# Hybrid-attention transformer block with four attention branches and a squared-ReLU MLP

A Trainium2 kernel in Tile, and a series of changes to it. Each change is traced through the code, then its result is given.

The kernel keeps 512 rows of `x` in SBUF as four row tiles, transposes them into high and low F32R halves, and forms each projection from three TensorE products per step (`mm3`). For each branch B, A, C and D it projects, normalises and transposes queries and keys, and then `attention` runs four heads per row tile: scores in an `s` bank, minimum and `Exp` in `ng`, transposes through `t`, value products in `o`. The loop emits `attention(m, i - 1)` behind the projection of row tile i, and `out_proj` adds the branch outputs to `x_sb` two branches at a time. The MLP then builds 32 tiles `u` and accumulates the down projection in four PSUM banks per half. Eight PSUM banks are divided by `PB` into tags `acc`, `o`, `s` and `t`; Tile's semaphores and the slot counts order all engines.

## The inputs

The reference program's inputs, by name, type and shape:

~~~text
x: float32 [1, 512, 1024]
attn_norm_g: float32 [1, 1024]
w_in: float32 [1, 1024, 2464]
moba_q_g: float32 [1, 64]
moba_k_g: float32 [1, 64]
mla_qlat_g: float32 [1, 256]
mla_kvlat_g: float32 [1, 128]
mla_w_uq: float32 [1, 256, 384]
mla_w_ukv: float32 [1, 128, 512]
mla_q_g: float32 [1, 96]
mla_k_g: float32 [1, 96]
dil_q_g: float32 [1, 64]
dil_k_g: float32 [1, 64]
swa_q_g: float32 [1, 64]
swa_k_g: float32 [1, 64]
swa_sinks: float32 [1, 4]
group_out_g: float32 [1, 4, 256]
w_o: float32 [1, 1024, 1024]
mlp_norm_g: float32 [1, 1024]
w_up: float32 [1, 1024, 4096]
w_down: float32 [1, 4096, 1024]
~~~

## The kernel

This version passes the check below.

~~~python
import math
import numpy as np
import concourse.bacc as bacc
import concourse.bass as bass
import concourse.tile as tile
from concourse import mybir
from concourse._compat import with_exitstack
from concourse.bass_utils import run_bass_kernel_spmd
from concourse.masks import make_identity
F32 = mybir.dt.float32
F32R = mybir.dt.float32r
ALU = mybir.AluOpType
AF = mybir.ActivationFunctionType
AX = mybir.AxisListType
PSUM = bass.MemoryType.PSUM
P = 128
S = 512
NT = S // P
DM = 1024
KC = DM // P
DFF = 4 * DM
FC = DFF // P
HD = 64
EPS = 1e-6
BIG = 3e38
NEG = -1e30
SLOPES = np.exp2(-8.0 * np.arange(1, 13, dtype=np.float32).reshape(4, 3) / 12).astype(np.float32)
SL = {"A": [float(v) for v in SLOPES[:, 0]],
      "C": [float(v) for v in SLOPES[:, 1]],
      "D": [float(v) for v in SLOPES[:, 2]]}
GROUPS = {
    "B": [(768, 416)],
    "A": [(0, 512)],
    "V": [(512, 256), (1696, 256)],
    "C": [(1184, 512)],
    "D": [(1952, 512)],
}
MIX_INDEX = {"A": 0, "B": 1, "C": 2, "D": 3}
def shape_tables():
    d = np.arange(P)[:, None] + 384 - np.arange(512)[None, :]
    dist = np.where(d >= 0, -d.astype(np.float32), NEG).astype(np.float32)
    mask = np.where(d >= 0, 0.0, NEG).astype(np.float32)
    mult = ((d >= 0) & (d <= 128)).astype(int) + ((d >= 0) & (d % 4 == 0)) + ((d >= 0) & (d % 16 == 0))
    lnc = np.where(mult > 0, np.log(np.maximum(mult, 1)), NEG).astype(np.float32)
    d2 = d[:, 256:]
    win = np.where((d2 >= 0) & (d2 < 128), -d2.astype(np.float32), NEG).astype(np.float32)
    inv = (1.0 / (10000.0 ** (np.arange(0, 32, 2, dtype=np.float32) / np.float32(32)))).astype(np.float32)
    ang = np.arange(S, dtype=np.float32)[:, None] * inv[None, :]
    c, s = np.cos(ang).astype(np.float32), np.sin(ang).astype(np.float32)
    rope = np.concatenate([c, c, -s, s], axis=1)
    rope = rope.reshape(NT, P, 64).transpose(1, 0, 2).reshape(P, NT * 64)
    inv_slope = np.ones((P, 16), np.float32)
    inv_slope[:, 0:4] = 1.0 / SLOPES[:, 0]
    for g in range(2):
        for kv in range(2):
            inv_slope[:, 8 + g * 2 + kv] = 1.0 / SLOPES[kv * 2 + g, 2]
    return np.ascontiguousarray(
        np.concatenate([dist, mask, lnc, win, rope, inv_slope], axis=1).astype(np.float32))
TAB_W = 512 * 3 + 256 + 256 + 16
@with_exitstack
def hybrid_kernel(ctx, tc, x, attn_norm_g, w_in, moba_q_g, moba_k_g, mla_qlat_g, mla_kvlat_g,
                  mla_w_uq, mla_w_ukv, mla_q_g, mla_k_g, dil_q_g, dil_k_g, swa_q_g, swa_k_g,
                  swa_sinks, group_out_g, w_o, mlp_norm_g, w_up, w_down, tables, out):
    nc = tc.nc
    const = ctx.enter_context(tc.tile_pool(name="const", bufs=1))
    big = ctx.enter_context(tc.tile_pool(name="big", bufs=1))
    wp = ctx.enter_context(tc.tile_pool(name="wp", bufs=1))
    sm = ctx.enter_context(tc.tile_pool(name="sm", bufs=4))
    ps = ctx.enter_context(tc.tile_pool(name="ps", bufs=1, space=PSUM))
    WB = 8
    PB = {"acc": 3, "o": 1, "s": 2, "t": 2}
    def bank(tag):
        return ps.tile([P, 512], F32, tag=tag, name="ps_" + tag, bufs=PB[tag])
    nc.scalar.preload_act_table_set("natural_log_exp_and_others")
    ident = const.tile([P, P], F32, name="ident")
    make_identity(nc, ident)
    x_sb = [big.tile([P, DM], F32, name=f"x{i}") for i in range(NT)]
    for i in range(NT):
        for hf in range(2):
            nc.sync.dma_start(out=x_sb[i][:, hf * 512:(hf + 1) * 512],
                              in_=x[0, i * P:(i + 1) * P, hf * 512:(hf + 1) * 512])
    NG = 35
    gall = const.tile([NG, P], F32, name="gall")
    nc.vector.memset(gall, 0.0)
    nc.scalar.dma_start(out=gall[0:8], in_=attn_norm_g.rearrange("o (k p) -> (o k) p", p=P))
    nc.scalar.dma_start(out=gall[8:16], in_=mlp_norm_g.rearrange("o (k p) -> (o k) p", p=P))
    nc.scalar.dma_start(out=gall[16:24], in_=group_out_g.rearrange("o g (k p) -> (o g k) p", p=P))
    nc.gpsimd.dma_start(out=gall[24:26], in_=mla_qlat_g.rearrange("o (k p) -> (o k) p", p=P))
    nc.gpsimd.dma_start(out=gall[26:27], in_=mla_kvlat_g)
    for r, g in enumerate((moba_q_g, moba_k_g, dil_q_g, dil_k_g, swa_q_g, swa_k_g)):
        for hf in range(2):
            (nc.scalar if hf else nc.gpsimd).dma_start(out=gall[27 + r:28 + r, hf * 64:hf * 64 + 64], in_=g)
    nc.gpsimd.dma_start(out=gall[33:34, 0:96], in_=mla_q_g)
    nc.gpsimd.dma_start(out=gall[34:35, 0:96], in_=mla_k_g)
    tabs = const.tile([P, TAB_W], F32, name="tabs")
    nc.gpsimd.dma_start(out=tabs, in_=tables)
    t_dist, t_mask, t_lnc = tabs[:, 0:512], tabs[:, 512:1024], tabs[:, 1024:1536]
    t_win = tabs[:, 1536:1792]
    t_rope = tabs[:, 1792:2048].rearrange("p (t c) -> p t c", c=64)
    t_isl = tabs[:, 2048:2064]
    rgain = const.tile([P, 4, 32], F32, name="rgain")
    for r, g in enumerate((mla_q_g, mla_k_g)):
        nc.gpsimd.dma_start(out=rgain[:, 2 * r, :], in_=g[0:1, 64:96].to_broadcast([P, 32]))
        nc.gpsimd.dma_start(out=rgain[:, 2 * r + 1, 0:16], in_=g[0:1, 80:96].to_broadcast([P, 16]))
        nc.gpsimd.dma_start(out=rgain[:, 2 * r + 1, 16:32], in_=g[0:1, 64:80].to_broadcast([P, 16]))
    sink = const.tile([P, 4], F32, name="sink")
    nc.gpsimd.dma_start(out=sink, in_=swa_sinks[0:1, :].to_broadcast([P, 4]))
    nsink = const.tile([P, 4], F32, name="nsink")
    nc.vector.tensor_scalar(nsink, sink, -1.0, None, op0=ALU.mult)
    gps = bank("t")
    nc.tensor.transpose(gps[:, 0:NG], gall, ident[0:NG, 0:NG])
    gcol = const.tile([P, NG], F32, name="gcol")
    nc.vector.tensor_copy(gcol, gps[:, 0:NG])
    gqk = const.tile([P, 4], F32, name="gqk")
    GQ = {"A": 0, "C": 1, "D": 2}
    for n, c in GQ.items():
        nc.vector.scalar_tensor_tensor(gqk[:, c:c + 1], gcol[:, 27 + 2 * c:28 + 2 * c], HD ** -0.5,
                                       gcol[:, 28 + 2 * c:29 + 2 * c], op0=ALU.mult, op1=ALU.mult)
    nc.vector.scalar_tensor_tensor(gqk[0:64, 3:4], gcol[0:64, 33:34], 96 ** -0.5, gcol[0:64, 34:35],
                                   op0=ALU.mult, op1=ALU.mult)
    nc.vector.memset(gqk[64:96, 3:4], 96 ** -0.5)
    ropet = const.tile([P, 4, NT, 32], F32, name="ropet")
    for r in range(4):
        nc.gpsimd.tensor_tensor(ropet[:, r], t_rope[:, :, 32 * (r % 2):32 * (r % 2) + 32],
                                rgain[:, r, None, :].to_broadcast([P, NT, 32]), op=ALU.mult)
    tabC = const.tile([P, 4, 512], F32, name="tabC")
    for h in range(4):
        nc.vector.scalar_tensor_tensor(tabC[:, h], t_dist, SL["C"][h], t_lnc, op0=ALU.mult, op1=ALU.add)
    def split(dst_h, dst_l, src, scale=None, src2=None, eng="a"):
        if scale is None:
            if eng == "a":
                nc.scalar.activation(dst_h, src, AF.Copy)
            else:
                nc.vector.tensor_copy(dst_h, src)
            nc.vector.tensor_tensor(dst_l, src, dst_h.bitcast(F32), op=ALU.subtract)
        else:
            nc.scalar.activation(dst_h, src, AF.Copy, scale=scale)
            nc.vector.scalar_tensor_tensor(dst_l, src, scale, dst_h.bitcast(F32),
                                           op0=ALU.mult, op1=ALU.subtract)
    def mm3(o, lh, ll, rh, rl, first, last):
        nc.tensor.matmul(o, lh, rh, start=first, stop=False)
        nc.tensor.matmul(o, lh, rl, start=False, stop=False)
        nc.tensor.matmul(o, ll, rh, start=False, stop=last)
    def load_w(pieces, rows, scale):
        raw = wp.tile([P, 512], F32, tag="wraw", name="wraw", bufs=3)
        o = 0
        for ap, w in pieces:
            nc.sync.dma_start(out=raw[:, o:o + w], in_=ap)
            o += w
        hi = wp.tile([P, 512], F32R, tag="whi", name="whi", bufs=WB)
        lo = wp.tile([P, 512], F32R, tag="wlo", name="wlo", bufs=WB)
        split(hi[:, 0:o], lo[:, 0:o], raw[:, 0:o], scale)
        return hi, lo
    def rstd(ss, n, cnt, post=None):
        m = sm.tile([P, 8], F32, tag="rs_m", name="rs_m")
        y = sm.tile([P, 8], F32, tag="rs_y", name="rs_y")
        t = sm.tile([P, 8], F32, tag="rs_t", name="rs_t")
        r = sm.tile([P, 8], F32, tag="rs_r", name="rs_r", bufs=6)
        m, y, t, rr = m[:, 0:n], y[:, 0:n], t[:, 0:n], r[:, 0:n]
        if isinstance(cnt, (list, tuple)):
            for a, b, c in cnt:
                nc.vector.tensor_scalar(m[:, a:b], ss[:, a:b], 1.0 / c, EPS, op0=ALU.mult, op1=ALU.add)
        else:
            nc.vector.tensor_scalar(m, ss, 1.0 / cnt, EPS, op0=ALU.mult, op1=ALU.add)
        nc.scalar.activation(y, m, AF.Ln)
        nc.scalar.activation(y, y, AF.Exp, scale=-0.5)
        nc.vector.tensor_tensor(t, y, y, op=ALU.mult)
        nc.vector.tensor_tensor(t, t, m, op=ALU.mult)
        nc.vector.tensor_scalar(t, t, -0.5, 1.5, op0=ALU.mult, op1=ALU.add)
        nc.vector.tensor_tensor(rr, y, t, op=ALU.mult)
        if post is not None:
            nc.vector.tensor_tensor(rr, rr, post, op=ALU.mult)
        return rr
    xTh = [big.tile([P, 4, S], F32R, tag=f"xTh{a}", name=f"xTh{a}") for a in range(2)]
    xTl = [big.tile([P, 4, S], F32R, tag=f"xTl{a}", name=f"xTl{a}") for a in range(2)]
    ss_x = const.tile([P, NT], F32, name="ss_x")
    def transposed(src, i, dh, dl, a):
        t = bank("t")
        for b in range(4):
            nc.tensor.transpose(t[:, b * P:(b + 1) * P], src[:, b * P:(b + 1) * P], ident)
        tv = t.rearrange("p (b c) -> p b c", c=P)
        split(dh[a][:, :, i * P:(i + 1) * P], dl[a][:, :, i * P:(i + 1) * P], tv)
    with tc.tile_pool(name="attn", bufs=1) as ap:
        def sumsq(src, dst):
            two = sm.tile([P, 2], F32, tag="two", name="two")
            for a in range(2):
                junk = ap.tile([P, 512], F32, tag="sq", name="junk", bufs=2)
                nc.scalar.activation(junk, src[:, a * 512:(a + 1) * 512], AF.Square, accum_out=two[:, a:a + 1])
            nc.vector.tensor_tensor(dst, two[:, 0:1], two[:, 1:2], op=ALU.add)
        for i in range(NT):
            for a in range(2):
                transposed(x_sb[i][:, a * 512:(a + 1) * 512], i, xTh, xTl, a)
        for i in range(NT):
            sumsq(x_sb[i], ss_x[:, i:i + 1])
        rx = const.tile([P, NT], F32, name="rx")
        nc.vector.tensor_copy(rx, rstd(ss_x, NT, DM))
        def width(g):
            return sum(w for _, w in GROUPS[g])
        def load_group(g):
            return [load_w([(w_in[0, k * P:(k + 1) * P, o:o + w], w) for o, w in GROUPS[g]],
                           P, gcol[:, k:k + 1]) for k in range(KC)]
        def in_mm(acc, wts, k, i, n):
            mm3(acc[:, 0:n], xTh[k // 4][:, k % 4, i * P:(i + 1) * P], xTl[k // 4][:, k % 4, i * P:(i + 1) * P],
                wts[k][0][:, 0:n], wts[k][1][:, 0:n], k == 0, k == KC - 1)
        def in_tile(g, wts, i):
            acc = bank("acc")
            for k in range(KC):
                in_mm(acc, wts, k, i, width(g))
            return acc
        KT, QT, V = {}, {}, {}
        def key_tiles(m):
            ts = [ap.tile([P, 2, 2, S], F32R, tag="kT", name=f"kT{m}{c}", bufs=3) for c in range(2 if m == "B" else 1)]
            if m == "B":
                KT[m] = [[t[0:96, hl] for t in ts] for hl in range(2)]
            else:
                KT[m] = [ts[0][:, hl, 0:1 if m == "D" else 2] for hl in range(2)]
        for m in "AC":
            V[m] = ap.tile([P, NT, 4, 64], F32, name=f"v{m}")
        V["D"] = ap.tile([P, NT, 2, 64], F32, name="vD")
        V["B"] = ap.tile([P, NT, 4, 64], F32, name="vB")
        def rep(r, a, n, w):
            return r[:, a:a + n].unsqueeze(2).to_broadcast([P, n, w])
        def qk_consume(m):
            def f(i, acc):
                nk = 2 if m == "D" else 4
                w = (4 + nk) * 64
                raw = ap.tile([P, 512], F32, tag="raw", name="raw", bufs=2)
                nc.scalar.activation(raw[:, 0:w], acc[:, 0:w], AF.Copy, scale=rx[:, i:i + 1])
                if m == "D":
                    nc.scalar.activation(V["D"][:, i].rearrange("p a b -> p (a b)"), acc[:, 384:512], AF.Copy,
                                         scale=rx[:, i:i + 1])
                sq = ap.tile([P, 512], F32, tag="sq", name="sq", bufs=2)
                nc.gpsimd.tensor_tensor(sq[:, 0:w], raw[:, 0:w], raw[:, 0:w], op=ALU.mult)
                ss = sm.tile([P, 8], F32, tag="ss", name="ss")
                nc.vector.tensor_reduce(ss[:, 0:4 + nk], sq[:, 0:w].rearrange("p (h d) -> p h d", d=64),
                                        op=ALU.add, axis=AX.X)
                nrm = ap.tile([P, 512], F32, tag="nrm", name="nrm", bufs=2)
                if m == "D":
                    ss2 = sm.tile([P, 8], F32, tag="ss2", name="ss2")
                    nc.vector.tensor_copy(ss2[:, 0:4].rearrange("p (g v) -> p g v", v=2),
                                          ss[:, 0:4].rearrange("p (v g) -> p g v", g=2))
                    nc.vector.tensor_copy(ss2[:, 4:6], ss[:, 4:6])
                    r = rstd(ss2[:, 0:6], 6, HD, t_isl[:, 8:14])
                    nc.gpsimd.tensor_tensor(
                        nrm[:, 0:256].rearrange("p (g v d) -> p g v d", g=2, v=2),
                        raw[:, 0:256].rearrange("p (v g d) -> p g v d", v=2, g=2),
                        r[:, 0:4].rearrange("p (g v) -> p g v", v=2).unsqueeze(3).to_broadcast([P, 2, 2, 64]),
                        op=ALU.mult)
                    nc.gpsimd.tensor_tensor(nrm[:, 256:384].rearrange("p (h d) -> p h d", d=64),
                                            raw[:, 256:384].rearrange("p (h d) -> p h d", d=64),
                                            rep(r, 4, 2, 64), op=ALU.mult)
                else:
                    r = rstd(ss[:, 0:8], 8, HD, t_isl[:, 0:8] if m == "A" else None)
                    nc.gpsimd.tensor_tensor(nrm.rearrange("p (h d) -> p h d", d=64),
                                            raw.rearrange("p (h d) -> p h d", d=64),
                                            rep(r, 0, 8, 64), op=ALU.mult)
                t = bank("t")
                for b in range(2 + nk // 2):
                    nc.tensor.transpose(t[:, b * P:(b + 1) * P], nrm[:, b * P:(b + 1) * P], ident)
                qh = ap.tile([P, 2, P], F32R, tag="qh", name="qh" + m, bufs=3)
                ql = ap.tile([P, 2, P], F32R, tag="ql", name="ql" + m, bufs=3)
                split(qh, ql, t[:, 0:256].rearrange("p (b c) -> p b c", c=P), gqk[:, GQ[m]:GQ[m] + 1])
                kv = t[:, 256:256 + nk * 64].rearrange("p (b c) -> p b c", c=P)
                sl = slice(i * P, (i + 1) * P)
                split(KT[m][0][:, :, sl], KT[m][1][:, :, sl], kv)
                QT[m, i] = (qh, ql)
            return f
        def v_consume(i, acc):
            for m, o in (("A", 0), ("C", 256)):
                nc.scalar.activation(V[m][:, i].rearrange("p a b -> p (a b)"), acc[:, o:o + 256], AF.Copy,
                                     scale=rx[:, i:i + 1])
        wuq, wukv = [], None
        def load_mla_w():
            nonlocal wukv
            for c in range(2):
                wuq.append(load_w([(mla_w_uq[0, c * P:(c + 1) * P, :], 384)], P, gcol[:, 24 + c:25 + c]))
            wukv = load_w([(mla_w_ukv[0], 512)], P, gcol[:, 26:27])
        def rope(dst, src, tab, i, nh, tmp):
            tcn, ts = ropet[:, tab, i], ropet[:, tab + 1, i]
            bc = lambda a: a.unsqueeze(1).to_broadcast([P, nh, a.shape[-1]])
            nc.gpsimd.tensor_tensor(tmp[:, :, 0:16], src[:, :, 16:32], bc(ts[:, 0:16]), op=ALU.mult)
            nc.gpsimd.tensor_tensor(tmp[:, :, 16:32], src[:, :, 0:16], bc(ts[:, 16:32]), op=ALU.mult)
            nc.gpsimd.tensor_tensor(dst, src, bc(tcn), op=ALU.mult)
            nc.gpsimd.tensor_tensor(dst, dst, tmp, op=ALU.add)
        def b_consume(i, acc):
            lat = ap.tile([P, 512], F32, tag="raw", name="lat", bufs=2)
            nc.scalar.activation(lat[:, 0:416], acc[:, 0:416], AF.Copy, scale=rx[:, i:i + 1])
            sq = ap.tile([P, 512], F32, tag="sq", name="sqb", bufs=2)
            nc.gpsimd.tensor_tensor(sq[:, 0:416], lat[:, 0:416], lat[:, 0:416], op=ALU.mult)
            ss = sm.tile([P, 8], F32, tag="ss", name="ssb")
            for c, (a, b) in enumerate(((0, 256), (256, 384), (384, 416))):
                nc.vector.tensor_reduce(ss[:, c:c + 1], sq[:, a:b], op=ALU.add, axis=AX.X)
            r = rstd(ss[:, 0:2], 2, [(0, 1, 256), (1, 2, 128)])
            nrm = ap.tile([P, 512], F32, tag="nrm", name="nrmb", bufs=2)
            nc.scalar.activation(nrm[:, 0:256], lat[:, 0:256], AF.Copy, scale=r[:, 0:1])
            nc.scalar.activation(nrm[:, 256:384], lat[:, 256:384], AF.Copy, scale=r[:, 1:2])
            t = bank("t")
            for b in range(3):
                nc.tensor.transpose(t[:, b * P:(b + 1) * P], nrm[:, b * P:(b + 1) * P], ident)
            lh = ap.tile([P, 384], F32R, tag="lath", name="lath", bufs=1)
            ll = ap.tile([P, 384], F32R, tag="latl", name="latl", bufs=1)
            split(lh, ll, t[:, 0:384])
            qp, kp = bank("s"), bank("s")
            for c in range(2):
                mm3(qp[:, 0:384], lh[:, c * P:(c + 1) * P], ll[:, c * P:(c + 1) * P],
                    wuq[c][0][:, 0:384], wuq[c][1][:, 0:384], c == 0, c == 1)
            mm3(kp, lh[:, 256:384], ll[:, 256:384], wukv[0], wukv[1], True, True)
            q = ap.tile([P, 512], F32, tag="raw", name="bq", bufs=2)[:, 0:384].rearrange("p (h d) -> p h d", d=96)
            kn = ap.tile([P, 4, 64], F32, tag="bkn", name="bkn", bufs=1)
            nc.scalar.activation(q.rearrange("p h d -> p (h d)"), qp[:, 0:384], AF.Copy)
            kpv = kp.rearrange("p (h d) -> p h d", d=128)
            nc.vector.tensor_copy(kn, kpv[:, :, 0:64])
            nc.scalar.activation(V["B"][:, i], kpv[:, :, 64:128], AF.Copy)
            q2 = ap.tile([P, 512], F32, tag="sq", name="bq2", bufs=2)[:, 0:384].rearrange("p (h d) -> p h d", d=96)
            k2 = ap.tile([P, 512], F32, tag="sq", name="bk2", bufs=2)[:, 0:256].rearrange("p (h d) -> p h d", d=64)
            nc.gpsimd.tensor_tensor(q2, q, q, op=ALU.mult)
            nc.gpsimd.tensor_tensor(k2, kn, kn, op=ALU.mult)
            ssq = sm.tile([P, 8], F32, tag="ss", name="ssq")
            nc.vector.tensor_reduce(ssq[:, 0:4], q2, op=ALU.add, axis=AX.X)
            nc.vector.tensor_reduce(ssq[:, 4:8], k2, op=ALU.add, axis=AX.X)
            nc.vector.tensor_scalar(ssq[:, 4:8], ssq[:, 4:8], ss[:, 2:3], None, op0=ALU.add)
            r2 = rstd(ssq, 8, 96)
            qn = ap.tile([P, 512], F32, tag="nrm", name="bqn", bufs=2)[:, 0:384].rearrange("p (h d) -> p h d", d=96)
            kc = ap.tile([P, 512], F32, tag="nrm", name="bkc", bufs=2)[:, 0:384].rearrange("p (h d) -> p h d", d=96)
            tmp = ap.tile([P, 4, 32], F32, tag="btmp", name="btmp", bufs=1)
            krt = ap.tile([P, 1, 64], F32, tag="bkr", name="bkr", bufs=1)
            nc.gpsimd.tensor_tensor(q, q, rep(r2, 0, 4, 96), op=ALU.mult)
            rope(qn[:, :, 64:96], q[:, :, 64:96], 0, i, 4, tmp)
            rope(krt[:, :, 0:32], lat[:, 384:416].unsqueeze(1), 2, i, 1, krt[:, :, 32:64])
            nc.gpsimd.tensor_tensor(kc[:, :, 0:64], kn, rep(r2, 4, 4, 64), op=ALU.mult)
            nc.gpsimd.tensor_tensor(kc[:, :, 64:96], krt[:, :, 0:32].to_broadcast([P, 4, 32]),
                                    rep(r2, 4, 4, 32), op=ALU.mult)
            nc.scalar.activation(qn[:, :, 0:64], q[:, :, 0:64], AF.Copy)
            tq, tk = bank("t"), bank("t")
            for h in range(4):
                nc.tensor.transpose(tq[0:96, h * P:(h + 1) * P], qn[:, h], ident)
            for h in range(4):
                nc.tensor.transpose(tk[0:96, h * P:(h + 1) * P], kc[:, h], ident)
            qh = ap.tile([96, 4, P], F32R, tag="qhB", name="qhB", bufs=2)
            ql = ap.tile([96, 4, P], F32R, tag="qlB", name="qlB", bufs=2)
            split(qh, ql, tq[0:96].rearrange("p (h c) -> p h c", c=P), gqk[0:96, 3:4])
            sl = slice(i * P, (i + 1) * P)
            for c in range(2):
                split(KT["B"][0][c][:, :, sl], KT["B"][1][c][:, :, sl],
                      tk[0:96, c * 256:(c + 1) * 256].rearrange("p (h c) -> p h c", c=P))
            QT["B", i] = (qh, ql)
        mixT = {}
        def attention(m, i):
            qh, ql = QT[m, i]
            k0 = max(0, i - 1) * P if m == "D" else 0
            n = (i + 1) * P - k0
            negm = sm.tile([P, 4], F32, tag="negm", name="negm")
            l = sm.tile([P, 4], F32, tag="l", name="l")
            o = bank("o")
            for h in range(4):
                if m == "B":
                    qs = (slice(0, 96), h)
                    kk = [t[h // 2][:, h % 2, k0:k0 + n] for t in KT[m]]
                elif m == "D":
                    qs = (slice(64 * (h // 2), 64 * (h // 2) + 64), h % 2)
                    kk = [t[qs[0], 0, k0:k0 + n] for t in KT[m]]
                else:
                    qs = (slice(64 * (h % 2), 64 * (h % 2) + 64), h // 2)
                    kk = [t[qs[0], qs[1], k0:k0 + n] for t in KT[m]]
                s = bank("s")
                mm3(s[:, 0:n], qh[qs[0], qs[1]], ql[qs[0], qs[1]], kk[0], kk[1], True, True)
                if m == "A":
                    tab, sc = t_dist[:, 512 - n:512], SL["A"][h]
                elif m == "B":
                    tab, sc = t_mask[:, 512 - n:512], 1.0
                elif m == "C":
                    tab, sc = tabC[:, h, 512 - n:512], 1.0
                else:
                    tab, sc = t_win[:, 256 - n:256], SL["D"][h]
                ng = ap.tile([P, 512], F32, tag="ng", name="ng", bufs=3)
                nc.vector.tensor_tensor_reduce(ng[:, 0:n], s[:, 0:n], tab, -sc,
                                               nsink[:, h:h + 1] if m == "D" else BIG,
                                               ALU.add, ALU.min, negm[:, h:h + 1])
                p = ng
                nc.scalar.activation(p[:, 0:n], ng[:, 0:n], AF.Exp, bias=negm[:, h:h + 1], scale=-1.0,
                                     accum_out=l[:, h:h + 1])
                t = bank("t")
                for j in range(n // P):
                    nc.tensor.transpose(t[:, j * P:(j + 1) * P], p[:, j * P:(j + 1) * P], ident)
                pT = ap.tile([P, 512], F32, tag="pT", name="pT", bufs=2)
                if h % 2:
                    nc.scalar.activation(pT[:, 0:n], t[:, 0:n], AF.Copy)
                else:
                    nc.vector.tensor_copy(pT[:, 0:n], t[:, 0:n])
                nb = n // P
                for j in range(nb):
                    nc.tensor.matmul(o[:, h * 64:(h + 1) * 64], pT[:, j * P:(j + 1) * P],
                                     V[m][:, k0 // P + j, h // 2 if m == "D" else h],
                                     start=(j == 0), stop=(j == nb - 1))
            if m == "D":
                e = sm.tile([P, 4], F32, tag="e", name="e")
                nc.vector.tensor_tensor(e, sink, negm, op=ALU.add)
                nc.scalar.activation(e, e, AF.Exp)
                nc.vector.tensor_tensor(l, l, e, op=ALU.add)
            rl = sm.tile([P, 4], F32, tag="rl", name="rl")
            nc.vector.reciprocal(rl, l)
            osb = ap.tile([P, 4, 64], F32, tag="osb", name="osb", bufs=2)
            nc.vector.tensor_tensor(osb, o[:, 0:256].rearrange("p (h d) -> p h d", d=64),
                                    rep(rl, 0, 4, 64), op=ALU.mult)
            of = osb.rearrange("p h d -> p (h d)")
            sq = ap.tile([P, 512], F32, tag="sq", name="osq", bufs=2)[:, 0:256]
            ss = sm.tile([P, 8], F32, tag="sso", name="sso")
            nc.scalar.activation(sq, of, AF.Square, accum_out=ss[:, 0:1])
            r = rstd(ss[:, 0:1], 1, 256)
            on = ap.tile([P, 256], F32, tag="on", name="on", bufs=2)
            nc.scalar.activation(on, of, AF.Copy, scale=r)
            t = bank("t")
            for b in range(2):
                nc.tensor.transpose(t[:, b * P:(b + 1) * P], on[:, b * P:(b + 1) * P], ident)
            sl = slice(i * P, (i + 1) * P)
            split(mixT[m][0][:, :, sl], mixT[m][1][:, :, sl], t[:, 0:256].rearrange("p (b c) -> p b c", c=P))
        def mix_tiles(m):
            mixT[m] = [ap.tile([P, 2, S], F32R, tag="mix" + c, name=f"mix{m}{c}", bufs=2) for c in "hl"]
        def out_proj(ms, done=None):
            for hf in range(2):
                wts = []
                for m in ms:
                    for b in range(2):
                        c = MIX_INDEX[m] * 2 + b
                        wts.append((m, b, load_w([(w_o[0, c * P:(c + 1) * P, hf * 512:(hf + 1) * 512], 512)], P,
                                                 gcol[:, 16 + c:17 + c])))
                for i in range(NT):
                    acc = bank("acc")
                    for q, (m, b, w) in enumerate(wts):
                        sl = slice(i * P, (i + 1) * P)
                        mm3(acc, mixT[m][0][:, b, sl], mixT[m][1][:, b, sl], w[0], w[1], q == 0, q == len(wts) - 1)
                    xs = x_sb[i][:, hf * 512:(hf + 1) * 512]
                    nc.vector.tensor_tensor(xs, acc, xs, op=ALU.add)
                    if done and hf == 1:
                        done(i)
        key_tiles("B")
        mix_tiles("B")
        wb = load_group("B")
        load_mla_w()
        accs = [bank("o")] + [bank("acc") for _ in range(3)]
        for k in range(KC):
            for i in range(NT):
                in_mm(accs[i], wb, k, i, width("B"))
        wv = None
        for i in range(NT):
            b_consume(i, accs[i])
            if wv is None:
                wv = load_group("V")
            v_consume(i, in_tile("V", wv, i))
            if i:
                attention("B", i - 1)
        attention("B", NT - 1)
        for m in "ACD":
            key_tiles(m)
            mix_tiles(m)
            wts = load_group(m)
            for i in range(NT):
                qk_consume(m)(i, in_tile(m, wts, i))
                if i:
                    attention(m, i - 1)
            attention(m, NT - 1)
            if m == "A":
                out_proj("BA")
        x1h = [big.tile([P, 4, S], F32R, tag=f"xTh{a}", name=f"x1h{a}") for a in range(2)]
        x1l = [big.tile([P, 4, S], F32R, tag=f"xTl{a}", name=f"x1l{a}") for a in range(2)]
        def x1_done(i):
            ss = sm.tile([P, 8], F32, tag="sso", name="ssx1")
            sumsq(x_sb[i], ss[:, 0:1])
            r = rstd(ss[:, 0:1], 1, DM)
            for a in range(2):
                xn = ap.tile([P, 512], F32, tag="nrm", name="x1n", bufs=2)
                nc.scalar.activation(xn, x_sb[i][:, a * 512:(a + 1) * 512], AF.Copy, scale=r)
                transposed(xn, i, x1h, x1l, a)
        out_proj("CD", x1_done)
    with tc.tile_pool(name="mlp", bufs=1) as mp:
        u = [mp.tile([P, S], F32, name=f"u{f}") for f in range(FC)]
        for G in range(DFF // 512):
            wts = [load_w([(w_up[0, k * P:(k + 1) * P, G * 512:(G + 1) * 512], 512)], P, gcol[:, 8 + k:9 + k])
                   for k in range(KC)]
            for b in range(4):
                acc = bank("acc")
                for k in range(KC):
                    wh, wl = (w[:, b * P:(b + 1) * P] for w in wts[k])
                    mm3(acc, wh, wl, x1h[k // 4][:, k % 4], x1l[k // 4][:, k % 4], k == 0, k == KC - 1)
                rl = mp.tile([P, S], F32, tag="relu", name="relu", bufs=2)
                nc.scalar.activation(rl, acc, AF.Relu)
                nc.gpsimd.tensor_tensor(u[G * 4 + b], rl, rl, op=ALU.mult)
        for hf in range(2):
            accs = [bank("acc") for _ in range(3)] + [bank("o")]
            for f in range(FC):
                uh = mp.tile([P, S], F32R, tag="uh", name="uh", bufs=3)
                ul = mp.tile([P, S], F32R, tag="ul", name="ul", bufs=3)
                split(uh, ul, u[f], eng="v")
                wh, wl = load_w([(w_down[0, f * P:(f + 1) * P, hf * 512:(hf + 1) * 512], 512)], P, None)
                for i in range(NT):
                    sl = slice(i * P, (i + 1) * P)
                    mm3(accs[i], uh[:, sl], ul[:, sl], wh, wl, f == 0, f == FC - 1)
            for i in range(NT):
                ot = mp.tile([P, 512], F32, tag="ot", name="ot", bufs=3)
                nc.vector.tensor_tensor(ot, accs[i], x_sb[i][:, hf * 512:(hf + 1) * 512], op=ALU.add)
                nc.sync.dma_start(out=out[0, i * P:(i + 1) * P, hf * 512:(hf + 1) * 512], in_=ot)
NAMES = ("x", "attn_norm_g", "w_in", "moba_q_g", "moba_k_g", "mla_qlat_g", "mla_kvlat_g", "mla_w_uq",
         "mla_w_ukv", "mla_q_g", "mla_k_g", "dil_q_g", "dil_k_g", "swa_q_g", "swa_k_g", "swa_sinks",
         "group_out_g", "w_o", "mlp_norm_g", "w_up", "w_down")
def kernel(**inputs):
    arrays = {n: np.ascontiguousarray(np.asarray(inputs[n])) for n in NAMES}
    arrays["tables"] = shape_tables()
    nc = bacc.Bacc("TRN2", target_bir_lowering=False, num_devices=1)
    args = {}
    feed = {}
    for n, a in arrays.items():
        args[n] = nc.dram_tensor(f"in_{n}_dram", a.shape, mybir.dt.from_np(a.dtype), kind="ExternalInput").ap()
        feed[f"in_{n}_dram"] = a
    out = nc.dram_tensor("out_0_dram", (1, S, DM), F32, kind="ExternalOutput").ap()
    with tile.TileContext(nc) as tc:
        hybrid_kernel(tc, out=out, **args)
    r = run_bass_kernel_spmd(nc, [feed], core_ids=[0])
    return np.asarray(r.results[0]["out_0_dram"])
~~~

## The check

Each version is built for the chip and then run in the instruction-level simulator with its race detector on. The run must end, and the outputs must be finite and agree with the reference within bounds. A version can fail by a data race (a PSUM bank conflict among them), a semaphore race, a deadlock, NaN or inf, wrong values, a read of memory that it has not written, or a refusal by the build. The simulator fills memory that was never written with NaN and refuses most reads of bytes that still belong to an earlier tile. Tile gives a tile its slot at its first write; tiles of one tag take their slots in the order in which the code first writes them, while other ready work may be reordered; a deadlock over slots is found when the kernel is built.

## Change 1, to the kernel above

~~~diff
--- before.py
+++ after.py
@@ -257,8 +257,8 @@
                 t = bank("t")
                 for b in range(2 + nk // 2):
                     nc.tensor.transpose(t[:, b * P:(b + 1) * P], nrm[:, b * P:(b + 1) * P], ident)
-                qh = ap.tile([P, 2, P], F32R, tag="qh", name="qh" + m, bufs=3)
-                ql = ap.tile([P, 2, P], F32R, tag="ql", name="ql" + m, bufs=3)
+                qh = ap.tile([P, 2, P], F32R, tag="qh", name="qh" + m, bufs=4)
+                ql = ap.tile([P, 2, P], F32R, tag="ql", name="ql" + m, bufs=4)
                 split(qh, ql, t[:, 0:256].rearrange("p (b c) -> p b c", c=P), gqk[:, GQ[m]:GQ[m] + 1])
                 kv = t[:, 256:256 + nk * 64].rearrange("p (b c) -> p b c", c=P)
                 sl = slice(i * P, (i + 1) * P)
@@ -372,7 +372,7 @@
                     tab, sc = tabC[:, h, 512 - n:512], 1.0
                 else:
                     tab, sc = t_win[:, 256 - n:256], SL["D"][h]
-                ng = ap.tile([P, 512], F32, tag="ng", name="ng", bufs=3)
+                ng = ap.tile([P, 512], F32, tag="ng", name="ng", bufs=2)
                 nc.vector.tensor_tensor_reduce(ng[:, 0:n], s[:, 0:n], tab, -sc,
                                                nsink[:, h:h + 1] if m == "D" else BIG,
                                                ALU.add, ALU.min, negm[:, h:h + 1])
~~~

The change gives the query tags `qh` and `ql` four slots each instead of three and gives the score tag `ng` two slots instead of three. Two things are to be checked: whether the `attn` pool, together with the other open pools, fits in SBUF at the new slot counts, and whether each `ng` slot in `attention` is released by its transposes without depending on a later head's `ng`.

A slot of `qh` or `ql` is 2 × 128 × 4 bytes, 1 KiB, and a slot of `ng` is 2 KiB. In KiB per partition `attn` holds `kT` 24, the mixes 16, the four `V` tiles 14, `qhB` and `qlB` 8, `qh` and `ql` 8, `ng` 4, `sq`, `raw`, `nrm` and `pT` 16, and 8.75 in smaller tags, in all 98.75. With tiles padded to 32 bytes, `const` takes 19.875, `big` 48, `wp` 38 and `sm` 1.5625. The sum is 206.1875, below the 224 − 16 = 208 that the Trainium skill's page "SBUF — State Buffer" leaves usable.

Each head writes `ng`, runs `Exp` in place through `p = ng`, and transposes `p` into `t`; those transposes read the slot last. They need a `t` bank, which earlier transposes return once copied out. A copy needs a `pT` slot, freed by an earlier head's value matmuls. For its `ng` slot head h + 2 waits only for head h's transposes, which stand earlier in the code. None of these waits points forward, so two slots turn over.

Verdict: it passes the check.

Result: the version passed the check.

## Change 2, on top of change 1

~~~diff
--- before.py
+++ after.py
@@ -372,7 +372,7 @@
                     tab, sc = tabC[:, h, 512 - n:512], 1.0
                 else:
                     tab, sc = t_win[:, 256 - n:256], SL["D"][h]
-                ng = ap.tile([P, 512], F32, tag="ng", name="ng", bufs=2)
+                ng = ap.tile([P, 512], F32, tag="ng", name="ng", bufs=3)
                 nc.vector.tensor_tensor_reduce(ng[:, 0:n], s[:, 0:n], tab, -sc,
                                                nsink[:, h:h + 1] if m == "D" else BIG,
                                                ALU.add, ALU.min, negm[:, h:h + 1])
~~~

The change sets the score tag `ng` back to three slots while the query tags `qh` and `ql` stay at four slots each. Two things are to be checked: whether each `ng` slot in `attention` is written again only after the transposes of its earlier tile have read it, and whether the `attn` pool, together with `const`, `big`, `wp` and `sm`, fits in a partition of SBUF.

In `attention` a head writes its `ng` slot with `tensor_tensor_reduce`, `Exp` rewrites it in place, and the transposes of `p` read it last. With three slots, head h + 3 writes next, and Tile holds that first write until head h's transposes have read. The order is kept.

In KiB per partition `attn` asks for `kT` 24, the mixes 16, the `V` tiles 14, `qhB` and `qlB` 8, `qh` and `ql` 8, `ng` 6, `sq`, `raw`, `nrm` and `pT` 16, `osb` and `on` 4, `lath` and `latl` 3, and `bkn`, `btmp` and `bkr` 1.75. That is 103,168 bytes.

The other pools stay open: `big` 48 KiB, `wp` 38, `const` 19.875 (`tabs` 8.0625, `tabC` 8, `ropet` 2, three tiles of 0.5, and 320 bytes of small tiles padded to 32), and `sm` 50 slots of 32 bytes. They take 110,016 bytes, so the sum is 213,184. The Trainium skill's page "SBUF — State Buffer" leaves about 208 KiB (224 less 16), about 212,800 bytes. Pool `attn` overruns the partition by a few hundred bytes on these tiles alone.

Verdict: the build refuses it.

Result: the version was refused by the build.

~~~text
ValueError: Not enough space for pool "attn" with 100.75 kb per partition, max_allocated=0 in MemoryType.SB. There was 100.40625 kb per partition left
  Pool allocated at kernel.py:183
  line 516, in kernel: hybrid_kernel(tc, out=out, **args)
~~~

## Change 3, to the kernel above

~~~diff
--- before.py
+++ after.py
@@ -486,17 +486,17 @@
                 nc.scalar.activation(rl, acc, AF.Relu)
                 nc.gpsimd.tensor_tensor(u[G * 4 + b], rl, rl, op=ALU.mult)
         for hf in range(2):
-            accs = [bank("acc") for _ in range(3)] + [bank("o")]
+            accs = [bank(t) for t in (("acc", "acc", "s", "s") if hf == 0 else ("t", "t", "t", "o"))]
             for f in range(FC):
-                uh = mp.tile([P, S], F32R, tag="uh", name="uh", bufs=3)
-                ul = mp.tile([P, S], F32R, tag="ul", name="ul", bufs=3)
+                uh = mp.tile([P, S], F32R, tag="uh", name="uh", bufs=2)
+                ul = mp.tile([P, S], F32R, tag="ul", name="ul", bufs=2)
                 split(uh, ul, u[f], eng="v")
                 wh, wl = load_w([(w_down[0, f * P:(f + 1) * P, hf * 512:(hf + 1) * 512], 512)], P, None)
                 for i in range(NT):
                     sl = slice(i * P, (i + 1) * P)
                     mm3(accs[i], uh[:, sl], ul[:, sl], wh, wl, f == 0, f == FC - 1)
             for i in range(NT):
-                ot = mp.tile([P, 512], F32, tag="ot", name="ot", bufs=3)
+                ot = mp.tile([P, 512], F32, tag="ot", name="ot", bufs=2)
                 nc.vector.tensor_tensor(ot, accs[i], x_sb[i][:, hf * 512:(hf + 1) * 512], op=ALU.add)
                 nc.sync.dma_start(out=out[0, i * P:(i + 1) * P, hf * 512:(hf + 1) * 512], in_=ot)
 NAMES = ("x", "attn_norm_g", "w_in", "moba_q_g", "moba_k_g", "mla_qlat_g", "mla_kvlat_g", "mla_w_uq",
~~~

The change places the down-projection accumulators in two `acc` and two `s` banks for the first half and three `t` banks and `o` for the second, and cuts `uh`, `ul` and `ot` to two slots. Two things are to be checked: whether every entry of `accs` can hold its own bank through the whole `f` loop, and whether `uh` and `ul` slots are released by each step's matmuls.

`PB` gives `acc` three banks, `s` two, `t` two and `o` one. Each entry of `accs` is written by three matmuls in each of the 32 steps of `f` and read only by the `tensor_tensor` into `ot` after the loop. Four banks must therefore be held together. The first half asks for two `acc` and two `s`, which exist. The second half asks for three `t` and `o`: at f = 0, `accs[0]` and `accs[1]` take both `t` banks, and `accs[2]` finds none for its first matmul.

A step's twelve matmuls read its `uh` and `ul`. In the first half all twelve run, so step f + 2 refills the slots that step f leaves. In the second half the matmuls into `accs[2]` never run, so steps 0 and 1 keep both slots and the `split` of step 2 gets none.

`accs[0]` and `accs[1]` then stop after two of 32 steps and are never read into `ot`. `accs[2]` waits for a `t` bank, the bank for step 31, step 31 for `uh`, and `uh` for `accs[2]`.

Verdict: it deadlocks.

Result: the version deadlocked.

~~~text
DeadlockException: Deadlock detected!
Tile uh_5770 (needed by I-5772, InstTensorCopy from kernel.py::134) is waiting for a slot of tag 'uh' (without tag= or offset=, a tile's tag is its name) of pool 'mlp' (bufs=2); all of that tag's slots are held by uh_5726, uh_5748.
Tile whi_5908 (needed by I-5910, InstActivation from kernel.py::132) is waiting for a slot of tag 'whi' (without tag= or offset=, a tile's tag is its name) of pool 'wp' (bufs=8); all of that tag's slots are held by whi_5732, whi_5754, whi_5776, whi_5798, whi_5820, whi_5842, whi_5864, whi_5886.
Tile ps_t_5724 (needed by I-5742, InstMatmult from kernel.py::141) is waiting for a slot of tag 't' of pool 'ps' (bufs=2); all of that tag's slots are held by ps_t_5722, ps_t_5723.
[cut]
~~~
